# A change to a kernel

A Trainium2 kernel in Tile for eight cores. Each change is traced through the code before it is run; then its result is given, and at the end why.

## The inputs

From the reference program:

~~~python
D_MODEL = 1024
BATCH = 1
SEQ = 512
DEPTH = 1
HEAD_DIM = 64
RMS_EPS = 1e-6
DSWA_PATTERNS = ((128, 1), (512, 4), (2048, 16))
DSWA_HEADS_PER_GROUP = 4
DSWA_HEADS = len(DSWA_PATTERNS) * DSWA_HEADS_PER_GROUP
DSWA_BLOCK = 128
A_WIDTH = DSWA_HEADS * HEAD_DIM
GLA_HEADS = 4
GLA_DK = D_MODEL // 2 // GLA_HEADS
GLA_DV = D_MODEL // GLA_HEADS
GLA_GATE_RANK = 16
GLA_TAU = 16.0
GLA_CHUNK = 64
DSA_HEADS = 12
IDX_HEADS = 8
IDX_DIM = 64
IDX_TOPK = 256
DSA_QBLOCK = 128
REL_BUCKETS = 32
REL_MAX_DIST = 2048
N_BIAS_HEADS = DSWA_HEADS + DSA_HEADS
D_FF = -(-8 * D_MODEL // (3 * 256)) * 256
PLE_DIM = 256
_IN_WIDTHS = (
    A_WIDTH, A_WIDTH, A_WIDTH,
    GLA_HEADS * GLA_DK, GLA_HEADS * GLA_DK,
    GLA_HEADS * GLA_DV, GLA_HEADS * GLA_DV, GLA_GATE_RANK,
    DSA_HEADS * HEAD_DIM, HEAD_DIM, HEAD_DIM,
    IDX_HEADS * IDX_DIM, IDX_DIM, IDX_HEADS,
)
N_IN = sum(_IN_WIDTHS)
kernel_name = "hybrid_dswa_gla_dsa_gated_block"
_drawn_inputs = setup_float32
def setup_float32(seed: int = 0) -> dict:
    key = jax.random.key(0)
    ks = iter(jax.random.split(key, 32))
    def nrm(shape, scale):
        return jax.random.normal(next(ks), shape, jnp.float32) * scale
    def gain(shape):
        return 1.0 + nrm(shape, 0.05)
    D = D_MODEL
    return {
        "x": nrm((BATCH, SEQ, D), 1.0),
        "p": nrm((DEPTH, BATCH, SEQ, PLE_DIM), 1.0),
        "rel_bias": nrm((REL_BUCKETS, N_BIAS_HEADS), 0.2),
        "norm_mix": gain((DEPTH, D)),
        "w_in": nrm((DEPTH, D, N_IN), D ** -0.5),
        "qn_a": gain((DEPTH, HEAD_DIM)),
        "kn_a": gain((DEPTH, HEAD_DIM)),
        "qn_c": gain((DEPTH, HEAD_DIM)),
        "kn_c": gain((DEPTH, HEAD_DIM)),
        "w_alpha2": nrm((DEPTH, GLA_GATE_RANK, GLA_HEADS * GLA_DK), GLA_GATE_RANK ** -0.5),
        "b_alpha": nrm((DEPTH, GLA_HEADS * GLA_DK), 0.1),
        "gla_norm": gain((DEPTH, GLA_DV)),
        "w_out_a": nrm((DEPTH, DSWA_HEADS_PER_GROUP * HEAD_DIM, D), (DSWA_HEADS_PER_GROUP * HEAD_DIM) ** -0.5),
        "w_out_b": nrm((DEPTH, GLA_HEADS * GLA_DV, D), (GLA_HEADS * GLA_DV) ** -0.5),
        "w_out_c": nrm((DEPTH, DSA_HEADS * HEAD_DIM, D), (DSA_HEADS * HEAD_DIM) ** -0.5),
        "w_gate": nrm((DEPTH, D, 3 * D), D ** -0.5),
        "b_gate": nrm((DEPTH, 3 * D), 0.1),
        "w_o": nrm((DEPTH, D, D), D ** -0.5),
        "norm_ffn": gain((DEPTH, D)),
        "w_ffn_gate": nrm((DEPTH, D, D_FF), D ** -0.5),
        "w_ffn_up": nrm((DEPTH, D, D_FF), D ** -0.5),
        "w_ffn_down": nrm((DEPTH, D_FF, D), D_FF ** -0.5),
        "norm_ple": gain((DEPTH, D)),
        "w_ple_gate": nrm((DEPTH, D, D), D ** -0.5),
        "w_ple_proj": nrm((DEPTH, PLE_DIM, D), PLE_DIM ** -0.5),
    }
def setup_float32(seed=0):
    import zlib
    import numpy as np
    out = dict(_drawn_inputs(seed))
    spreads = {}
    factors = {'qn_a': 8.0,
     'kn_a': 8.0,
     'qn_c': 8.0,
     'kn_c': 8.0,
     'b_alpha': 3.862,
     'gla_norm': 3.583,
     'b_gate': 4.271,
     'norm_ple': 22.812,
     'rel_bias': 4.822}
    for name, (base, spread) in spreads.items():
        noise = np.random.default_rng([zlib.crc32(name.encode()), seed]).standard_normal(out[name].shape)
        drawn = base * np.exp(spread * noise) if base else spread * noise
        out[name] = __import__('jax').numpy.asarray(drawn.astype(out[name].dtype))
    for name, factor in factors.items():
        out[name] = (out[name] * factor).astype(out[name].dtype)
    return out
def setup_inputs():
    return {k: jnp.asarray(v).astype(jnp.bfloat16) for k, v in setup_float32(0).items()}
~~~

## The kernel

This version passes the check below. Parts that the changes do not touch are left out, as marked.

~~~python
import math
import ml_dtypes
import numpy as np
import concourse.bass as bass
from concourse import mybir
BF = mybir.dt.bfloat16
F32 = mybir.dt.float32
AF = mybir.ActivationFunctionType
ALU = mybir.AluOpType
AX = mybir.AxisListType
NEG = -1e30
GROUPS = [list(range(8))]
EPS = 1e-6
# ... lines 14 to 24 left out
TW = 2112
# ... lines 26 to 41 left out
def kernel(tc, ins, outs):
    nc = tc.nc
    out = outs[0]
    V, S, P, T, Y = nc.vector, nc.scalar, nc.gpsimd, nc.tensor, nc.sync
# ... lines 46 to 63 left out
    with contextlib.ExitStack() as es:
        W = es.enter_context(tc.tile_pool(name="w", bufs=1))
        R8 = es.enter_context(tc.tile_pool(name="r8", bufs=8))
        R = es.enter_context(tc.tile_pool(name="r", bufs=2))
        PS = es.enter_context(tc.tile_pool(name="ps", bufs=6, space=bass.MemoryType.PSUM))
        PT = es.enter_context(tc.tile_pool(name="pt", bufs=2, space=bass.MemoryType.PSUM))
# ... lines 70 to 78 left out
        def at(shape, name, dt=BF):
            if name in B1:
                return R8.tile(shape, dt, name=name, tag="b1")
            if name in B2:
                return R.tile(shape, dt, name=name, tag="rst")
            return W.tile(shape, dt, name=name, tag=TAGS.get(name, name))
        def ps(name="ps"):
            return PS.tile([128, 512], F32, name=name, tag="ps")
        def pst(name="pst"):
            return PT.tile([128, 1024], BF, name=name, tag="pt")
        def psq_(name):
            return PT.tile([128, 512], F32, name=name, tag="pt")
        dma_log = []
        hold = []
        def wdma(out, in_):
            d = Y.dma_start(out=out, in_=in_)
            for e in hold:
                tc.add_manual_dep(d.ins, e.ins.name, mybir.DependencyInfo(mybir.DependencyClass.Sync, mybir.DependencyReason.DATA), reason="behind the exchange")
            size = 1
            for n in out.shape:
                size *= n
            dma_log.append((d, size))
            ahead = 0
            for e, sz in reversed(dma_log[:-1]):
                ahead += sz
                if ahead >= 4 * 65536 * 2:
                    tc.add_manual_dep(d.ins, e.ins.name, mybir.DependencyInfo(mybir.DependencyClass.Sync, mybir.DependencyReason.DATA), reason="bounded queue")
                    break
        xo = wt([64, 1024], "xo")
        Y.dma_start(out=xo[:], in_=x_d[bass.ds(pid * 64, 64), :])
        cst = wt([128, 384], "cst")
        S.dma_start(out=cst[:], in_=c_cst[:, :])
        idb, jb, gm = cst[:, 0:128], cst[:, 128:256], cst[:, 256:384]
        gcol = wt([128, 3, 8], "gcol")
        S.dma_start(out=gcol[:, 0, :], in_=bass.AP(ins["norm_mix"], 0, [[1, 128], [128, 8]]))
        wc = wt([128, 8, 1480], "wc")
        wc_src = w_in[:, 5392:6872].rearrange("(k p) n -> p k n", p=128)
        for c0, c1 in ((1408, 1480), (896, 1408), (768, 896)):
            Y.dma_start(out=wc[:, :, c0:c1], in_=wc_src[:, :, c0:c1])
        wal = wt([128, 8, 16], "wal")
        Y.dma_start(out=wal[:], in_=w_in[:, 5376:5392].rearrange("(k p) n -> p k n", p=128))
        cm = wt([128, 256], "cm")
        for hf in range(2):
            Y.dma_start(out=cm[64 * hf:64 * hf + 64, :], in_=bass.AP(c_cm, 448 - 64 * pid + 256 * hf, [[1, 64], [1, 256]]))
        oh = wt([33, TW], "oh")
        Y.dma_start(out=oh[:, TC0:TC1], in_=c_g0[:, bass.ds(2 - 2 * pp, 1022)])
        Y.dma_start(out=oh[:, TC1:TCC], in_=c_g12[:, :])
        Y.dma_start(out=oh[:, TCC:TW], in_=c_cc[:, bass.ds(448 - 64 * pid, 578)])
        rb = wt([33, 16], "rb")
        V.memset(rb[:], 0.0)
        colb = wt([128, 16], "colb")
        V.memset(colb[:], 0.0)
        V.memset(rb[32:33, :], 1.0)
        Y.dma_start(out=rb[0:32, 0:3], in_=ins["rel_bias"][:, 0:12].rearrange("b (g h) -> b g h", h=4)[:, :, bass.ds(hh, 1)].rearrange("b g o -> b (g o)"))
        Y.dma_start(out=rb[0:32, 3:15], in_=ins["rel_bias"][:, 12:24])
        wa2 = wt([16, 128], "wa2")
        Y.dma_start(out=wa2[:], in_=ins["w_alpha2"][0][:, bass.ds(hh * 128, 128)])
        wab = wt([128, 8704], "wab")
        wb = wab[:, 0:4096].rearrange("p (j k n) -> p j k n", j=4, k=8)
# ... lines 138 to 145 stand in the diff
                wdma(tile_[:, k:k + step], v[:, k:k + step])
        ones = wt([128, 128], "ones")
        P.memset(ones[:], 1.0)
        onesf = wt([64, 128], "onesf", F32)
        P.memset(onesf[:], 1.0)
        mhalf = wt([128, 1], "mhalf", F32)
        P.memset(mhalf[:], -0.5)
# ... lines 153 to 155 left out
        iif = wt([128, 64], "iif", F32)
        P.tensor_copy(iif[0:64, :], idb[0:64, 0:64])
        P.tensor_copy(iif[64:128, :], idb[64:128, 64:128])
# ... lines 159 to 161 left out
        P.tensor_scalar(out=id2[:], in0=idb[:], scalar1=2.0, scalar2=None, op0=ALU.mult)
        iib = wt([128, 2, 128], "iib")
        P.memset(iib[:], 0.0)
        jj = wt([64, 128], "jj", F32)
        def rsqrt(out_ap, in_ap, n, scale, parts, eng=None):
            tmp = R.tile([128, 16], F32, name="rsm", tag="rsm")
            if eng is None:
                S.activation(tmp[0:parts, 0:n], in_ap, AF.Copy, scale=scale)
                P.tensor_scalar(out=tmp[0:parts, 0:n], in0=tmp[0:parts, 0:n], scalar1=EPS, scalar2=None, op0=ALU.add)
                P.tensor_tensor(out=out_ap, in0=tmp[0:parts, 0:n], in1=mhalf[0:parts, :].to_broadcast([parts, n]), op=ALU.pow)
            else:
                eng.tensor_scalar(out=tmp[0:parts, 0:n], in0=in_ap, scalar1=scale, scalar2=EPS, op0=ALU.mult, op1=ALU.add)
                P.tensor_tensor(out=out_ap, in0=tmp[0:parts, 0:n], in1=mhalf[0:parts, :].to_broadcast([parts, n]), op=ALU.pow)
        def row_bcast(rs, n, name, eng=None):
            dg = R.tile([64, 4, 64], F32, name="dg_" + name, tag="dg")
            (eng or P).tensor_tensor(out=dg[:, 0:n, :], in0=iif[0:64, :].unsqueeze(1).to_broadcast([64, n, 64]), in1=rs.unsqueeze(2).to_broadcast([64, n, 64]), op=ALU.mult)
            pb = ps("pbc_" + name)
            T.matmul(pb[:, 0:64 * n], onesf[:], dg[:, 0:n, :], start=True, stop=True)
            return pb
# ... lines 181 to 191 left out
        for h in range(2):
            sl = slice(4 * h, 4 * h + 4)
# ... lines 194 to 197 left out
        for h in range(2):
            sl = slice(4 * h, 4 * h + 4)
# ... lines 200 to 209 left out
        def proj_own(dst, col0, m, rev=True):
# ... lines 211 to 222 left out
        V.tensor_tensor(out=ikf[:], in0=pki[:, 0:64], in1=rsbI[:], op=ALU.mult)
        mI = at([128, 2, 64], "mI")
        V.tensor_copy(mI[:, 0, :], ikf[:])
        V.tensor_tensor(out=mI[:, 1, :], in0=ikf[:], in1=mI[:, 0, :], op=ALU.subtract)
        xgn = xgf[:, :, ::-1]
        uo1 = at([128, 8, 64], "uo1")
        V.tensor_tensor(out=uo1[:], in0=xgn, in1=rsbI[:].unsqueeze(1).to_broadcast([128, 8, 64]), op=ALU.mult)
        rs2 = at([64, 1], "rs2", F32)
        V.scalar_tensor_tensor(out=rs2[:], in0=rso[:], scalar=1.0 / 64, in1=rso[:], op0=ALU.mult, op1=ALU.mult)
# ... lines 232 to 235 left out
        for k in range(8):
            for s in range(2):
                for e in range(2):
                    T.matmul(pw[64 * e:64 * e + 64, 0:8], uo[:, k, s, :], wc[:, k, 1472:1480], start=(k == 0 and s == 0), stop=(k == 7 and s == 1))
# ... lines 240 to 246 left out
        uG = at([128, 8, 8, 64], "uG")
        alT = at([16, 8, 64], "alT")
        iqn = at([128, 2, 256], "iqn")
        S.copy(iqn[:, 0, :], pq[:, 0:256])
        V.tensor_tensor(out=iqn[:, 1, :], in0=pq[:, 0:256], in1=iqn[:, 0, :], op=ALU.subtract)
# ... lines 252 to 256 left out
        iws = at([128, 4], "iws", F32)
        for e in range(2):
            V.tensor_copy(iws[64 * e:64 * e + 64, :], pw[64 * e:64 * e + 64, 0:8].rearrange("p (t e) -> p t e", e=2)[:, :, e])
        rsr = at([128, 2], "rsr", F32)
        V.tensor_copy(rsr[:, 0:1], prr[:, 0:1])
        V.scalar_tensor_tensor(out=rsr[:, 1:2], in0=rsr[:, 0:1], scalar=1.0 / 64, in1=rsr[:, 0:1], op0=ALU.mult, op1=ALU.mult)
        uTR = at([128, 8, 768], "uTR")
        uT = uTR[:, :, 0:512]
        uR = uTR[:, :, 512:768].rearrange("p k (f t) -> p k f t", f=2)
        colf = wt([128, 16], "colf", F32)
        nba = at([128, 1], "nba", F32)
        with tc.collective(replica_groups=GROUPS, shared_outs=[ika[:], uG[:], alT[:]], sems=3) as cc:
            sems = cc.sems
            incs = [cc.remote_dma_broadcast_einops(ika[:].rearrange("p r s c -> p r (s c)"), mI[:].rearrange("p s c -> p (s c)"), remote_sem=sems[0], repeat="R p f -> S p R f"),
                    cc.remote_dma_broadcast_einops(uG[:].rearrange("p r k c -> p r (k c)"), uo1[:].rearrange("p k c -> p (k c)"), remote_sem=sems[1], repeat="R p f -> S p R f")]
            col(ins["qn_c"], 0, 0, 0, two, 128)
            incs.append(cc.remote_dma_broadcast_einops(alT[:], alo[:], remote_sem=sems[2], repeat="R p f -> S p R f"))
# ... lines 274 to 289 stand in the diff
        pk = ps("pk")
        proj_hi(pk[0:64, 0:64], 768, 64, rev=False)
        proj_hi(pk[0:64, 64:128], 832, 64, rev=False)
        tabs = at([16, TW], "tabs")
        def table(j, pb):
# ... lines 295 to 309 stand in the diff
        sqk = at([64, 64], "sqk")
# ... lines 311 to 328 stand in the diff
        def top(r0, r1, *between):
            between = list(between)
            for r in range(r0, r1):
                V.max(vals[:, 8 * r + 1:8 * r + 9], cur[0])
                if between:
                    between.pop(0)()
                if r < 15:
                    nxt = work[:, r % 2, :]
                    V.match_replace(out=nxt, in_to_replace=vals[:, 8 * r + 1:8 * r + 9], in_values=cur[0], imm_value=-3e38)
                    cur[0] = nxt
                if between:
# ... lines 340 to 362 stand in the diff
        wa_src = w_in[:, 0:2304].rearrange("(k p) (t s) -> p k t s", p=128, s=256)
        def load_wa(d, t):
            wdma(wa[:, :, d, :], wa_src[:, :, t, bass.ds(hh * 64, 64)])
# ... lines 366 to 383 stand in the diff
            for g in range(2):
                Y.dma_start(out=biasA[:, r, 512 + 128 * g:640 + 128 * g], in_=tab_ap((1 + g) * TW + TC1 + 256 * g, [[1, 128], [1, 128]]))
        wg = wt([128, 8, 384], "wg")
        wg_src = ins["w_gate"][0][:, bass.ds(pid * 384, 384)].rearrange("(k p) n -> p k n", p=128)
        for k in range(0, 8, 2):
            wdma(wg[:, k:k + 2], wg_src[:, k:k + 2])
        Y.dma_start(out=colb[:, 7:10], in_=bass.AP(ins["b_gate"], pid * 384, [[1, 128], [128, 3]]))
        Y.dma_start(out=gcol[:, 1, :], in_=bass.AP(ins["norm_ffn"], 0, [[1, 128], [128, 8]]))
        Y.dma_start(out=gcol[:, 2, :], in_=bass.AP(ins["norm_ple"], 0, [[1, 128], [128, 8]]))
# ... lines 393 to 417 stand in the diff
        en = bpack[:, 4, :]
        S.activation(en, bcum, AF.Exp, scale=1.0 / 16)
        S.activation(ep, bcum, AF.Exp, scale=-1.0 / 16)
        top(7, 8)
        kin = at([128, 512], "kin")
        qin = at([128, 512], "qin")
# ... lines 424 to 448 stand in the diff
                sl = slice(64 * e, 64 * e + 64)
                T.matmul(psq[sl, t:t + 1], sqq[sl, t * 64:(t + 1) * 64], ones[sl, 0:1], start=True, stop=True)
# ... lines 451 to 480 stand in the diff
        stb = at([128, 7, 128], "stb")
        def st_step(n):
            a, b = n // 2, n % 2
            if n == 0:
# ... lines 485 to 509 stand in the diff
        rG = at([128, 8, 3, 64], "rG")
# ... lines 511 to 518 stand in the diff
        def add_C(t):
            P.tensor_tensor(out=LC[:, t, :], in0=LC[:, t, :], in1=biasC[:, t, :], op=ALU.add)
        def logits_C(t):
            pl = psq_("plC")
            T.matmul(pl[:], qT2[:, t, :, :], kT, start=True, stop=True)
            S.activation(LC[:, t, :], pl[:], AF.Copy, scale=rsq[:, t:t + 1])
# ... lines 525 to 564 stand in the diff
        woc = wt([128, 6, 1024], "woc")
        wload(woc, ins["w_out_c"][0], 6, 2)
        woa = wt([128, 2, 1024], "woa")
        wload(woa, ins["w_out_a"][0], 2, 2)
        po = wt([64, 256], "po")
        Y.dma_start(out=po[:], in_=ins["p"][0][0][bass.ds(pid * 64, 64), :])
        oC = at([128, 6, 64], "oC")
        nmC = at([128, 6], "nmC", F32)
# ... lines 573 to 579 stand in the diff
            if t % 3 == 0:
                poCs[t // 3] = ps("poC")
            poC = poCs[t // 3]
            pt = pst("pt_pC")
            for j in range(4):
                T.transpose(pt[:, j * 128:(j + 1) * 128], pCs[t][:, j * 128:(j + 1) * 128], idb[:])
            pTC = R.tile([128, 512], BF, name="pTC", tag="pTC")
            cp(pTC[:], pt[:, 0:512])
            return lambda: [T.matmul(poC[:, (t % 3) * 64:(t % 3) * 64 + 64], pTC[:, j * 128:(j + 1) * 128], vC[:, j, :], start=(j == 0), stop=(j == 3)) for j in range(4)]
        oCrs = {}
        def c_fin(g):
            gs = slice(3 * g, 3 * g + 3)
# ... lines 592 to 594 left out
            V.tensor_tensor(out=oCrs[g][:], in0=poCs[g][:, 0:192].rearrange("p (t d) -> p t d", t=3), in1=lr[:].unsqueeze(2).to_broadcast([128, 3, 64]), op=ALU.mult)
        def c_tr(g):
            gs = slice(3 * g, 3 * g + 3)
            pt = pst("pt_oC")
            for t in range(3):
                T.transpose(pt[0:64, t * 128:(t + 1) * 128], oCrs[g][:, t, :], idb[:])
            ptv = pt[0:64, 0:384].rearrange("p (t e q) -> p t e q", t=3, e=2)
            V.tensor_copy(oC[0:64, gs, :], ptv[:, :, 0, ::-1])
            S.copy(oC[64:128, gs, :], ptv[:, :, 1, ::-1])
        mG = at([128, 8, 3, 64], "mG")
        pgts = {}
        def gate_mm(j, k0, k1):
            if j not in pgts:
                pgts[j] = ps("pgate")
            for k in range(k0, k1):
                T.matmul(pgts[j][:], wg[:, k, 128 * j:128 * j + 128], uG[:, :, k, :], start=(k == 0), stop=(k == 7))
        def gate_fin(j):
            S.activation(mG[:, :, j, :], pgts[j][:].rearrange("p (s c) -> p s c", s=8), AF.Tanh, bias=colf[:, 7 + j:8 + j], scale=0.5)
# ... lines 613 to 616 left out
        def a_soft(r):
            pg0 = pg0s[r]
            L = R.tile([128, 768], F32, name="LA", tag="LA")
            nm = R.tile([128, 2], F32, name="nmA", tag="nmA")
            V.tensor_tensor_reduce(out=L[:, 0:512], in0=pg0[:], in1=biasA[:, r, 0:512], scale=-1.0, scalar=3e38, op0=ALU.add, op1=ALU.min, accum_out=nm[:, 0:1])
            V.tensor_tensor_reduce(out=L[:, 512:768], in0=pg12[:, r * 256:(r + 1) * 256], in1=biasA[:, r, 512:768], scale=-1.0, scalar=nm[:, 0:1], op0=ALU.add, op1=ALU.min, accum_out=nm[:, 1:2])
            pAx = at([128, 768], "pAx%d" % r)
            S.activation(pAx[:], L[:], AF.Exp, bias=nm[:, 1:2], scale=-1.0, accum_out=lA[:, r:r + 1])
            pAs.append(pAx)
        def a_out(r, cp):
            pt = pst("pt_pA")
            for j in range(6):
                T.transpose(pt[:, j * 128:(j + 1) * 128], pAs[r][:, j * 128:(j + 1) * 128], idb[:])
            pTA = R.tile([128, 768], BF, name="pTA", tag="pTA")
            cp(pTA[:], pt[:, 0:768])
            vi = [0, 1, 2, 3, 4 + 2 * r, 5 + 2 * r]
            return lambda: [T.matmul(poA[:, r * 64:r * 64 + 64], pTA[:, j * 128:(j + 1) * 128], vA[:, vi[j], :], start=(j == 0), stop=(j == 5)) for j in range(6)]
# ... lines 634 to 639 left out
                    T.matmul(pys[j][:, f * 64:(f + 1) * 64], w_[:, k, f * 128:(f + 1) * 128], o_[:, k, :], start=(k == 0), stop=(k == kn - 1))
        def y_gate(j):
            g = at([128, 8, 64], "yg%d" % j)
            for h in range(2):
# ... lines 644 to 653 stand in the diff
            for i, n, m_ in ((1, 2, jb), (2, 3, idb), (3, 4, idb)):
                T.transpose(ptq[64:128, 256 * i + r * 128:256 * i + 128 + r * 128], nA[:, 5 * r + n, :], m_[:])
# ... lines 656 to 664 stand in the diff
        V.tensor_scalar(out=qkB[:], in0=ptk[0:64, 0:512], scalar1=colf[0:64, 3:4], scalar2=None, op0=ALU.mult)
        poT = ps("poT")
        for a in range(4):
            T.matmul(poT[:, a * 128:(a + 1) * 128], vB[:, a, :], attT[:, a, :], start=True, stop=False)
            for b in range(2):
# ... lines 670 to 678 stand in the diff
            T.matmul(pg0s[r][:], qkA[0:64, r * 128:(r + 1) * 128], qkB[:], start=True, stop=True)
        a_log(0)
        pg12 = ps("pg12")
        for r in range(2):
            rs_ = slice(r * 128, r * 128 + 128)
# ... lines 684 to 739 stand in the diff
        gate_fin(2)
        incG = cc.remote_dma_broadcast_einops(rG[:].rearrange("p s j c -> p s (j c)"), mG[:].rearrange("p s j c -> p s (j c)"), remote_sem=semG, rearrange="R p S f -> S p R f")
        o5()
        c_tr(0)
# ... lines 744 to 746 left out
        V.tensor_reduce(out=ssB[:], in_=rBv[0:64, :, :, 64:66], axis=AX.XY, op=ALU.add)
# ... lines 748 to 750 left out
        dgB = R.tile([64, 4, 64], F32, name="dg_B", tag="dg")
        V.tensor_tensor(out=dgB[:], in0=iif[0:64, :].unsqueeze(1).to_broadcast([64, 4, 64]), in1=rsB[:].unsqueeze(2).to_broadcast([64, 4, 64]), op=ALU.mult)
        c_tr(1)
        pbB = ps("pbc_B")
        T.matmul(pbB[:, 0:256], onesf[:], dgB[:], start=True, stop=True)
# ... lines 756 to 769 left out
        wdma(wfd[0:96, 2, :], ins["w_ffn_down"][0][bass.ds(pid * 352 + 256, 96), :])
# ... lines 771 to 779 left out
        V.tensor_tensor(out=GAB[:], in0=yga[:], in1=ygb[:], op=ALU.add)
        GT = at([128, 8, 64], "GT")
        ygc = at([128, 8, 64], "yg2")
        for h in range(2):
            pyc = ps("pyc")
            sl = slice(4 * h, 4 * h + 4)
# ... lines 786 to 793 left out
        for k0 in (0, 4):
# ... lines 795 to 798 left out
        def row_stats(sq, nm_, scale, fill=None):
# ... lines 800 to 808 left out
            pb = ps("pbc_" + nm_)
# ... lines 810 to 820 left out
        with tc.collective(replica_groups=GROUPS, shared_outs=[fT[0], fT[1], rsbA[:]], sems=3) as cc:
            sems = cc.sems
            incs = []
            for h in range(2):
                sl = slice(4 * h, 4 * h + 4)
# ... lines 826 to 828 left out
                incs.append(cc.remote_dma_broadcast_einops(fT[h].rearrange("p s k c -> p s (k c)"), fo[:, sl].rearrange("p k c -> p (k c)"), remote_sem=sems[h], repeat="R p f -> S p R f"))
# ... lines 830 to 832 left out
            pb = row_stats(sqf, "f", 0.5, lambda: warm(5))
            rsm = at([128, 64], "rsmf", F32)
            V.tensor_copy(rsm[:], pb[:, 0:64])
            incs.append(cc.remote_dma_broadcast_einops(rsbA[:], rsm[:], remote_sem=sems[2], repeat="R p f -> S p R f"))
# ... lines 837 to 878 left out
        with tc.collective(replica_groups=GROUPS, shared_outs=[mrD[:, 1, 512 * a:512 * b] for a, b in pieces], sems=3) as cc:
            sems = cc.sems
            incs = []
            for i, (a, b) in enumerate(pieces):
# ... lines 883 to 892 left out
                incs.append(cc.remote_dma_broadcast_einops(rDs[i].rearrange(flat), mDs[i].rearrange(flat), remote_sem=sems[i], rearrange="R p S f -> S p R f"))
            pt = pst("pt_p")
# ... lines 895 to 944 left out
        with tc.collective(replica_groups=GROUPS, shared_outs=[oAll[:, 1024 * a:1024 * b] for a, b in outs_], sems=3) as cc:
            sems = cc.sems
            incs = []
            for i, (a, b) in enumerate(outs_):
# ... lines 949 to 953 left out
                pt = pst("pt_o")
# ... lines 955 to 957 left out
                incs.append(cc.remote_dma_broadcast_einops(oAs[i], oR[:, 128 * a:128 * b], remote_sem=sems[i], repeat="R p f -> S p R f"))
# ... lines 959 to 962 left out
~~~

## The check

Each version is built for the chip and then run in the instruction-level simulator with its race detector on. The run must end, and the outputs must be finite and agree with the reference within bounds. A version can fail by a data race, a semaphore race, a deadlock, NaN or inf, wrong values, a read of memory that it has not written, or a refusal by the build. The simulator fills memory that was never written with NaN and refuses most reads of bytes that still belong to an earlier tile. Tile gives a tile its slot at its first write; tiles of one tag take their slots in the order in which the code first writes them, while other ready work may be reordered; a deadlock over slots is found when the kernel is built. The race detector takes semaphore waits and drains, with what follows from them, as order. Queue order serves between TensorE's matmuls and transposes, except in the row-tile case below; on another engine it does not order a compute instruction's write after an earlier compute instruction's read, whatever the distance. It also counts as data races, when nothing orders them, two engines on one PSUM bank and 32-partition quadrant, reads included; two matmuls from different row tiles of one tiling mode into one bank and quadrant; and two Pool instructions in which different Q7 cores both read or both write the same 16 partitions, the cores being counted from each operand's start partition. A wait on an engine's compute instruction covers its earlier compute instructions. Most reads of SBUF or PSUM bytes last written under another tensor's name are refused, padding included.

## Change 1, to the kernel above

~~~diff
--- before.py
+++ after.py
@@ -138,8 +138,6 @@
         wa = wab[:, 4096:8704].rearrange("p (k t s) -> p k t s", k=8, t=9)
         for j, off in enumerate([hh * 128 + 2304, hh * 128 + 2816, hh * 256 + pp * 128 + 3328, hh * 256 + pp * 128 + 4352]):
             wdma(wb[:, j], w_in[:, bass.ds(off, 128)].rearrange("(k p) n -> p k n", p=128))
-        for k in range(0, 8, 4):
-            wdma(wc[:, k:k + 4, 0:768], wc_src[:, k:k + 4, 0:768])
         def wload(tile_, src, kk_, step):
             v = src.rearrange("(k p) n -> p k n", p=128)
             for k in range(0, kk_, step):
@@ -274,16 +272,19 @@
             for i, t_ in enumerate([ika, uG, alT]):
                 cc.wait_inc(sems[i], incs[i], acquire=[t_[:]])
         acc = at([128, 2, 512], "acc", F32)
+        iifw = at([128, 4, 64], "iifw", F32)
+        V.tensor_tensor(out=iifw[:], in0=iif[:].unsqueeze(1).to_broadcast([128, 4, 64]), in1=iws[:].unsqueeze(2).to_broadcast([128, 4, 64]), op=ALU.mult)
+        rls = []
         for t in range(4):
             pi = ps("pidx")
             for s in range(2):
                 T.matmul(pi[:], iqs[:, t, :, :], ika[:, :, s, :], start=(s == 0), stop=(s == 1))
-            rl = R.tile([128, 512], F32, name="rl", tag="LA")
-            S.activation(rl[:], pi[:], AF.Relu)
-            if t == 0:
-                V.tensor_scalar(out=acc[:, 0, :], in0=rl[:], scalar1=iws[:, 0:1], scalar2=None, op0=ALU.mult)
+            rl = acc[:, t, :] if t < 2 else R.tile([128, 512], F32, name="rl", tag="LA")[:]
+            if t % 2 == 0:
+                S.activation(rl, pi[:], AF.Relu)
             else:
-                V.scalar_tensor_tensor(out=acc[:, t % 2, :], in0=rl[:], scalar=iws[:, t:t + 1], in1=acc[:, (t + 1) % 2, :], op0=ALU.mult, op1=ALU.add)
+                V.tensor_scalar(out=rl, in0=pi[:], scalar1=0.0, scalar2=None, op0=ALU.max)
+            rls.append(rl)
         def proj_hi(dst, col0, m, rev=True):
             for k in range(8):
                 T.matmul(dst, wc[:, k, col0:col0 + m], uo[:, k, 0, :] if rev else uo[:, k, 0, ::-1], start=(k == 0), stop=(k == 7))
@@ -295,15 +296,10 @@
             n = min(512, TW - 512 * j)
             T.matmul(pb[0:16, 0:n], rb[:], oh[:, 512 * j:512 * j + n], start=True, stop=True)
             S.copy(tabs[:, 512 * j:512 * j + n], pb[0:16, 0:n])
-        for j in range(3):
-            table(j, ps("pb"))
         pss_ = ps("pscore")
-        pbq = ps("pbq")
-        def proj_q(k0, k1):
-            for k in range(k0, k1):
-                T.matmul(pbq[:], wb[:, 0, k, :], uG[:, :, k, :], start=(k == 0), stop=(k == 7))
-        for hf in range(2):
-            T.matmul(pss_[64 * hf:64 * hf + 64, 0:256], iif[:], acc[:, 1, 256 * hf:256 * hf + 256], start=True, stop=True)
+        for t in range(4):
+            for hf in range(2):
+                T.matmul(pss_[64 * hf:64 * hf + 64, 0:256], iifw[:, t, :], rls[t][:, 256 * hf:256 * hf + 256], start=(t == 0), stop=(t == 3))
         score = at([128, 256], "score", F32)
         V.tensor_tensor(out=score[:], in0=pss_[:, 0:256], in1=cm[:], op=ALU.add)
         mk = at([64, 128], "mk")
@@ -311,18 +307,25 @@
         S.activation(sqk[:], pk[0:64, 0:64], AF.Square)
         pssk = psq_("pssk")
         T.matmul(pssk[0:64, 0:1], sqk[:], ones[0:64, 0:1], start=True, stop=True)
+        pbq = ps("pbq")
+        def proj_q(k0, k1):
+            for k in range(k0, k1):
+                T.matmul(pbq[:], wb[:, 0, k, :], uG[:, :, k, :], start=(k == 0), stop=(k == 7))
         def copy_uT(k):
             P.tensor_copy(uT[:, k:k + 2, :].rearrange("p k (r c) -> p k r c", r=8), uG[:, :, k:k + 2, :].rearrange("p r k c -> p k r c"))
-        rsk = at([64, 1], "rsk", F32)
-        copy_uT(0)
         P.tensor_copy(colf[:, 6:7], colb[:, 6:7])
         P.tensor_scalar(out=nba[:], in0=colb[:, 6:7], scalar1=-1.0, scalar2=None, op0=ALU.mult)
         P.tensor_copy(colf[:, 1:2], colb[:, 1:2])
+        P.tensor_scalar(out=colf[:, 0:1], in0=colb[:, 0:1], scalar1=0.125, scalar2=None, op0=ALU.mult)
+        rsk = at([64, 1], "rsk", F32)
+        copy_uT(0)
         rsqrt(rsk[:], pssk[0:64, 0:1], 1, rs2[:, 0:1], 64)
         P.tensor_tensor(out=rsk[:], in0=rsk[:], in1=rso[:], op=ALU.mult)
         dgk = R.tile([64, 4, 64], F32, name="dg_k", tag="dg")
         P.tensor_tensor(out=dgk[:, 0:1, :], in0=iif[0:64, :].unsqueeze(1).to_broadcast([64, 1, 64]), in1=rsk[:].unsqueeze(2).to_broadcast([64, 1, 64]), op=ALU.mult)
         copy_uT(2)
+        kg = at([64, 64], "kg", F32)
+        S.activation(kg[:], pk[0:64, 0:64], AF.Copy, scale=colf[0:64, 1:2])
         vals = at([128, 129], "vals", F32)
         work = at([128, 2, 256], "work", F32)
         cur = [score[:]]
@@ -340,23 +343,19 @@
                     between.pop(0)()
         top(0, 1, lambda: V.memset(vals[:, 0:1], 3e38), lambda: V.tensor_tensor(out=mk[:, 64:128], in0=pk[0:64, 64:128], in1=rsbI[0:64, :], op=ALU.mult))
         proj_q(0, 4)
-        kg = at([64, 64], "kg", F32)
-        S.activation(kg[:], pk[0:64, 0:64], AF.Copy, scale=colf[0:64, 1:2])
         pz = ps("pz")
         T.matmul(pz[:], wa2[:], alT[:].rearrange("p r c -> p (r c)"), start=True, stop=True)
-        zab = bpack_ab = None
         bpack = at([128, 5, 512], "bpack", F32)
         zab = bpack[:, 0, :]
+        zmn = bpack[:, 1, :]
         S.activation(zab, pz[:], AF.Abs, bias=colf[:, 6:7])
         S.activation(zab, zab, AF.Exp, scale=-1.0)
-        zmn = bpack[:, 1, :]
         S.activation(zmn, pz[:], AF.Relu, bias=nba[:, 0:1], scale=-1.0)
         proj_q(4, 8)
-        for j in range(3, 5):
-            table(j, psq_("pb"))
         S.activation(zab, zab, AF.Ln, bias=1.0)
+        pbk_ = psq_("pbc_k")
+        T.matmul(pbk_[:, 0:64], onesf[:], dgk[:, 0:1, :], start=True, stop=True)
         tabd = DR.tile([16, TW], BF, name="tabd")
-        Y.dma_start(out=tabd[:], in_=tabs[:])
         td = tabd[:]
         def tab_ap(off, dims):
             return bass.AP(td.tensor, off + td.offset, dims)
@@ -366,18 +365,19 @@
         def ycol(src, off, dst_p, c, dims, n):
             Y.dma_start(out=colb[dst_p:dst_p + n, c:c + 1], in_=bass.AP(src, off, dims + [[1, 1]]))
         wa_order = list(enumerate([0, 1, 2, 5, 4, 7, 8, 3, 6]))
-        for d, t in wa_order[:4]:
+        for d, t in wa_order[:7]:
+            load_wa(d, t)
+        for k in range(0, 8, 4):
+            wdma(wc[:, k:k + 4, 0:768], wc_src[:, k:k + 4, 0:768])
+        for d, t in wa_order[7:]:
             load_wa(d, t)
         ycol(ins["qn_a"], 0, 0, 2, two, 128)
         ycol(ins["kn_a"], 0, 0, 3, two, 128)
         ycol(ins["gla_norm"], pp * 128, 0, 5, [[1, 128]], 128)
-        for d, t in wa_order[4:7]:
-            load_wa(d, t)
+        Y.dma_start(out=tabd[:], in_=tabs[:])
         biasC = at([128, 6, 512], "biasC")
         for e in range(2):
             Y.dma_start(out=biasC[64 * e:64 * e + 64], in_=tab_ap((3 + e) * TW + TCC, [[1, 64], [2 * TW, 6], [1, 512]]))
-        for d, t in wa_order[7:]:
-            load_wa(d, t)
         biasA = at([128, 2, 768], "biasA")
         for r in range(2):
             Y.dma_start(out=biasA[:, r, 0:512], in_=tab_ap(TC0 + 1 - r, [[4, 128], [1, 512]]))
@@ -393,25 +393,26 @@
         def proj_all(dst, lhs):
             for k in range(8):
                 T.matmul(dst, lhs(k), uG[:, :, k, :], start=(k == 0), stop=(k == 7))
-        pbk_ = psq_("pbc_k")
-        T.matmul(pbk_[:, 0:64], onesf[:], dgk[:, 0:1, :], start=True, stop=True)
         pbk = ps("pbk")
         proj_all(pbk[:], lambda k: wb[:, 1, k, :])
+        for j in range(2):
+            table(j, psq_("pb"))
         pr = ps("pbr")
         proj_all(pr[:], lambda k: wb[:, 3, k, :])
-        top(1, 4)
+        for j in range(2, 5):
+            table(j, psq_("pb"))
+        top(1, 5)
         V.tensor_tensor(out=mk[:, 0:64], in0=pbk_[0:64, 0:64], in1=kg[:], op=ALU.mult)
         kva = at([64, 8, 128], "kva")
         copy_uT(4)
+        copy_uT(6)
         cmk = tc.collective(replica_groups=GROUPS, shared_outs=[kva[:]], sems=1)
         cck = cmk.__enter__()
         (semk,) = cck.sems
         inck = cck.remote_dma_broadcast_einops(kva[:], mk[:], remote_sem=semk, repeat="R p f -> S p R f")
         P.tensor_tensor(out=zmn, in0=zmn, in1=zab, op=ALU.add)
-        copy_uT(6)
-        P.tensor_scalar(out=colf[:, 0:1], in0=colb[:, 0:1], scalar1=0.125, scalar2=None, op0=ALU.mult)
         P.tensor_copy(uR, uT.rearrange("p k (t f) -> p k f t", f=4)[:, :, bass.ds(gpp * 2, 2), :])
-        top(4, 7)
+        top(5, 7)
         bcum = bpack[:, 2, :]
         V.tensor_tensor_scan(out=bcum, data0=scm[:], data1=zmn, initial=0.0, op0=ALU.mult, op1=ALU.add)
         ep = bpack[:, 3, :]
@@ -424,25 +425,81 @@
         V.tensor_tensor(out=kin[:], in0=pbk[:], in1=en, op=ALU.mult)
         top(8, 9)
         V.scalar_tensor_tensor(out=qin[:], in0=pbq[:], scalar=128 ** -0.5, in1=ep, op0=ALU.mult, op1=ALU.mult)
-        top(9, 12)
+        top(9, 13)
         vB = at([128, 4, 128], "vB")
         pv = ps("pbv")
         for a in range(4):
             for k in range(8):
                 T.matmul(pv[:, a * 128:(a + 1) * 128], uT[:, k, a * 128:(a + 1) * 128], wb[:, 2, k, :], start=(k == 0), stop=(k == 7))
-        pcq = ps("pcq")
-        for t in range(6):
-            proj_hi(pcq[:, t * 64:(t + 1) * 64], t * 128, 128)
         th = bpack[:, 2, :]
         S.activation(th, pr[:], AF.Tanh, scale=0.5)
         S.copy(vB[:], pv[:].rearrange("p (a d) -> p a d", a=4))
-        sqq = at([128, 384], "sqq")
-        S.activation(sqq[:], pcq[:, 0:384], AF.Square)
+        prb = at([128, 512], "prb")
+        S.copy(prb[:], pr[:])
         kend = at([128, 8, 64], "kend")
         P.tensor_tensor(out=kend[:], in0=kin[:].rearrange("p (n c) -> p n c", n=8), in1=ep[:, 63::64].unsqueeze(2).to_broadcast([128, 8, 64]), op=ALU.mult)
+        P.tensor_scalar(out=colf[:, 2:3], in0=colb[:, 2:3], scalar1=0.125, scalar2=None, op0=ALU.mult)
+        P.tensor_copy(colf[:, 3:4], colb[:, 3:4])
+        P.tensor_scalar(out=colf[:, 5:6], in0=colb[:, 5:6], scalar1=0.5, scalar2=None, op0=ALU.mult)
+        pA = [ps("pA0"), None]
+        sqA = at([128, 14, 64], "sqA")
+        vA = at([128, 8, 64], "vA")
+        ssA = at([128, 14], "ssA", F32)
+        rA = at([128, 14], "rA", F32)
+        nA = at([128, 14, 64], "nA")
+        def proj_A(r, d0, d1):
+            for k in range(8):
+                T.matmul(pA[r][:, 64 * d0:64 * d1], uR[:, k, r, :], wa[:, k, d0:d1, :], start=(k == 0), stop=(k == 7))
+        def sq_A(r):
+            S.activation(sqA[:, 5 * r:5 * r + 5, :], pA[r][:, 0:320].rearrange("p (t d) -> p t d", t=5), AF.Square)
+            S.copy(vA[:, 4 + 2 * r:6 + 2 * r, :], pA[r][:, 320:448].rearrange("p (t d) -> p t d", t=2))
+        def norm_A(t0, t1, tmp):
+            n = t1 - t0
+            P.tensor_tensor(out=rA[:, t0:t1], in0=tmp[:, 0:n], in1=mhalf[:].to_broadcast([128, n]), op=ALU.pow)
+        def ssum_A(t0, t1):
+            n = t1 - t0
+            V.tensor_reduce(out=ssA[:, t0:t1], in_=sqA[:, t0:t1], axis=AX.X, op=ALU.add)
+            tmp = R.tile([128, 16], F32, name="rsm", tag="rsm")
+            V.tensor_scalar(out=tmp[:, 0:n], in0=ssA[:, t0:t1], scalar1=1.0 / 64, scalar2=EPS, op0=ALU.mult, op1=ALU.add)
+            norm_A(t0, t1, tmp)
+        def nrm(r):
+            V.tensor_tensor(out=nA[:, 5 * r:5 * r + 5, :], in0=pA[r][:, 0:320].rearrange("p (t d) -> p t d", t=5), in1=rA[:, 5 * r:5 * r + 5].unsqueeze(2).to_broadcast([128, 5, 64]), op=ALU.mult)
+        proj_A(0, 0, 7)
         patt = ps("patt")
         for a in range(4):
             T.matmul(patt[:, a * 128:(a + 1) * 128], kin[:, a * 128:(a + 1) * 128], qin[:, a * 128:(a + 1) * 128], start=True, stop=True)
+        pA[1] = ps("pA1")
+        proj_A(1, 0, 7)
+        kendT = at([128, 4, 128], "kendT")
+        pt = pst("pt_ke")
+        for a in range(4):
+            T.transpose(pt[:, a * 128:(a + 1) * 128], kend[:, 2 * a:2 * a + 2, :], idb[:])
+        sq_A(0)
+        S.copy(kendT[:], pt[:, 0:512].rearrange("p (a d) -> p a d", a=4))
+        attT = at([128, 4, 128], "attT")
+        S.copy(attT[:], patt[:].rearrange("p (a d) -> p a d", a=4))
+        sq_A(1)
+        S.activation(th, th, AF.Copy, bias=1.0)
+        pcq = psq_("pcq")
+        for t in range(6):
+            proj_hi(pcq[:, t * 64:(t + 1) * 64], t * 128, 128)
+        pkv = [ps("pkv0"), ps("pkv1")]
+        for n in range(7):
+            a, b = n // 2, n % 2
+            T.matmul(pkv[b][:, a * 128:(a + 1) * 128], kendT[64 * b:64 * b + 64, a, :], vB[64 * b:64 * b + 64, a, :], start=True, stop=True)
+        sqq = at([128, 384], "sqq")
+        S.activation(sqq[:], pcq[:, 0:384], AF.Square)
+        qT2 = at([64, 6, 2, 64], "qT2")
+        for e in range(2):
+            sl = slice(64 * e, 64 * e + 64)
+            S.activation(qT2[:, :, e, :], pcq[sl, 0:384].rearrange("p (t q) -> p t q", t=6), AF.Copy, scale=colf[sl, 0:1])
+        P.tensor_tensor(out=attT[:], in0=attT[:], in1=gm[:].unsqueeze(1).to_broadcast([128, 4, 128]), op=ALU.mult)
+        pA4 = ps("pA4")
+        pA4v = pA4[:].rearrange("p (a t d) -> p a t d", a=4, t=2)
+        def proj_A4(a):
+            for k in range(8):
+                T.matmul(pA4[:, a * 128:(a + 1) * 128], uT[:, k, a * 128:(a + 1) * 128], wa[:, k, 7:9, :], start=(k == 0), stop=(k == 7))
+        proj_A4(0)
         psq = psq_("pssq")
         for t in range(6):
             for e in range(2):
@@ -451,30 +508,15 @@
         rsq = at([128, 6], "rsq", F32)
         rsm_q = R.tile([128, 16], F32, name="rsm", tag="rsm")
         S.activation(rsm_q[:, 0:6], psq[:, 0:6], AF.Copy, scale=rsr[:, 1:2])
-        qT2 = at([64, 6, 2, 64], "qT2")
-        for e in range(2):
-            sl = slice(64 * e, 64 * e + 64)
-            S.activation(qT2[:, :, e, :], pcq[sl, 0:384].rearrange("p (t q) -> p t q", t=6), AF.Copy, scale=colf[sl, 0:1])
-        kendT = at([128, 4, 128], "kendT")
-        pt = pst("pt_ke")
-        for a in range(4):
-            T.transpose(pt[:, a * 128:(a + 1) * 128], kend[:, 2 * a:2 * a + 2, :], idb[:])
-        S.copy(kendT[:], pt[:, 0:512].rearrange("p (a d) -> p a d", a=4))
-        attT = at([128, 4, 128], "attT")
-        S.copy(attT[:], patt[:].rearrange("p (a d) -> p a d", a=4))
+        for a in range(1, 4):
+            proj_A4(a)
+        ssum_A(0, 10)
         P.tensor_scalar(out=rsm_q[:, 0:6], in0=rsm_q[:, 0:6], scalar1=EPS, scalar2=None, op0=ALU.add)
         P.tensor_tensor(out=rsq[:], in0=rsm_q[:, 0:6], in1=mhalf[:].to_broadcast([128, 6]), op=ALU.pow)
         P.tensor_scalar(out=rsq[:], in0=rsq[:], scalar1=rsr[:, 0:1], scalar2=None, op0=ALU.mult)
-        P.tensor_tensor(out=attT[:], in0=attT[:], in1=gm[:].unsqueeze(1).to_broadcast([128, 4, 128]), op=ALU.mult)
-        pkv = [ps("pkv0"), ps("pkv1")]
-        for n in range(7):
-            a, b = n // 2, n % 2
-            T.matmul(pkv[b][:, a * 128:(a + 1) * 128], kendT[64 * b:64 * b + 64, a, :], vB[64 * b:64 * b + 64, a, :], start=True, stop=True)
-        prb = at([128, 512], "prb")
-        S.copy(prb[:], pr[:])
-        S.activation(th, th, AF.Copy, bias=1.0)
+        S.activation(sqA[:, 10:14, :], pA4v[:, :, 0, :], AF.Square)
+        S.copy(vA[:, 0:4, :], pA4v[:, :, 1, :])
         sr = bpack[:, 4, :]
-        P.tensor_tensor(out=sr, in0=th, in1=prb[:], op=ALU.mult)
         cck.wait_inc(semk, inck, acquire=[kva[:]])
         cmk.__exit__(None, None, None)
         stf = bpack[:, 0:2, :].rearrange("p a c -> p (a c)")[:, 0:896].rearrange("p (n d) -> p n d", n=7)
@@ -485,25 +527,7 @@
                 V.tensor_copy(stf[:, 0, :], pkv[0][:, 0:128])
             else:
                 V.scalar_tensor_tensor(out=stf[:, n, :], in0=stf[:, n - 1, :], scalar=ep[:, 64 * n + 63:64 * n + 64], in1=pkv[b][:, a * 128:(a + 1) * 128], op0=ALU.mult, op1=ALU.add)
-        top(12, 16, *[lambda n=n: st_step(n) for n in range(7)])
-        P.tensor_scalar(out=colf[:, 2:3], in0=colb[:, 2:3], scalar1=0.125, scalar2=None, op0=ALU.mult)
-        P.tensor_copy(colf[:, 3:4], colb[:, 3:4])
-        P.tensor_scalar(out=colf[:, 5:6], in0=colb[:, 5:6], scalar1=0.5, scalar2=None, op0=ALU.mult)
-        pA = [ps("pA0"), ps("pA1")]
-        sqA = at([128, 14, 64], "sqA")
-        vA = at([128, 8, 64], "vA")
-        ssA = at([128, 14], "ssA", F32)
-        rA = at([128, 14], "rA", F32)
-        nA = at([128, 14, 64], "nA")
-        def proj_A(r, d0, d1):
-            for k in range(8):
-                T.matmul(pA[r][:, 64 * d0:64 * d1], uR[:, k, r, :], wa[:, k, d0:d1, :], start=(k == 0), stop=(k == 7))
-        def norm_A(t0, t1):
-            n = t1 - t0
-            V.tensor_reduce(out=ssA[:, t0:t1], in_=sqA[:, t0:t1], axis=AX.X, op=ALU.add)
-            tmp = R.tile([128, 16], F32, name="rsm", tag="rsm")
-            V.tensor_scalar(out=tmp[:, 0:n], in0=ssA[:, t0:t1], scalar1=1.0 / 64, scalar2=EPS, op0=ALU.mult, op1=ALU.add)
-            P.tensor_tensor(out=rA[:, t0:t1], in0=tmp[:, 0:n], in1=mhalf[:].to_broadcast([128, n]), op=ALU.pow)
+        top(13, 16, lambda: st_step(0), lambda: st_step(1), lambda: nrm(0), lambda: st_step(2), lambda: nrm(1))
         mB = at([128, 8, 66], "mB")
         sqo = at([128, 512], "sqo")
         rB = at([128, 8, 66], "rB")
@@ -511,8 +535,6 @@
         rcA = at([64, 8, 32], "rcA")
         mA = at([64, 8, 2, 16], "mA")
         P.memset(mB[64:128, :, 64:66], 0.0)
-        proj_A(0, 0, 4)
-        proj_A(1, 0, 4)
         kT = kva[:, :, 0:64]
         LC = at([128, 6, 512], "LC", F32)
         vC = at([128, 4, 64], "vC")
@@ -525,40 +547,32 @@
             add_C(t)
         logits_C(0)
         logits_C(1)
+        P.tensor_tensor(out=sr, in0=th, in1=prb[:], op=ALU.mult)
+        oth = at([128, 129], "oth", F32)
+        V.tensor_copy(oth[0:64, :], vals[64:128, :])
+        V.tensor_copy(oth[64:128, :], vals[0:64, :])
+        st_step(3)
+        mn = at([128, 129], "mn", F32)
+        V.tensor_tensor(out=mn[:], in0=vals[:], in1=oth[:, 128::-1], op=ALU.min)
+        st_step(4)
+        thr = at([128, 1], "thr", F32)
+        V.tensor_reduce(out=thr[:], in_=mn[:], axis=AX.X, op=ALU.max)
+        st_step(5)
+        selm = at([128, 256], "selm")
+        V.tensor_scalar(out=selm[:], in0=score[:], scalar1=thr[:, 0:1], scalar2=NEG, op0=ALU.is_lt, op1=ALU.mult)
+        st_step(6)
+        pm = ps("pmask")
+        for hf in range(2):
+            T.matmul(pm[:, 256 * hf:256 * hf + 256], iib[:, hf, :], selm[:], start=True, stop=True)
+        pmS = at([128, 512], "pmS")
+        S.copy(pmS[:], pm[:])
+        ssum_A(10, 14)
         logits_C(2)
-        for r in range(2):
-            proj_A(r, 4, 7)
-            S.activation(sqA[:, 5 * r:5 * r + 5, :], pA[r][:, 0:320].rearrange("p (t d) -> p t d", t=5), AF.Square)
-            S.copy(vA[:, 4 + 2 * r:6 + 2 * r, :], pA[r][:, 320:448].rearrange("p (t d) -> p t d", t=2))
-        logits_C(3)
         pt = pst("pt_v")
         for a in range(8):
             pb_ = 64 * (a % 2)
             T.transpose(pt[pb_:pb_ + 64, (a // 2) * 64:(a // 2) * 64 + 64], kva[:, a, 64:128], idb[0:64, 0:64])
         S.copy(vC[:], pt[:, 0:256].rearrange("p (a d) -> p a d", a=4))
-        pA4 = ps("pA4")
-        pA4v = pA4[:].rearrange("p (a t d) -> p a t d", a=4, t=2)
-        def proj_A4(a):
-            for k in range(8):
-                T.matmul(pA4[:, a * 128:(a + 1) * 128], uT[:, k, a * 128:(a + 1) * 128], wa[:, k, 7:9, :], start=(k == 0), stop=(k == 7))
-        proj_A4(0)
-        oth = at([128, 129], "oth", F32)
-        V.tensor_copy(oth[0:64, :], vals[64:128, :])
-        V.tensor_copy(oth[64:128, :], vals[0:64, :])
-        mn = at([128, 129], "mn", F32)
-        V.tensor_tensor(out=mn[:], in0=vals[:], in1=oth[:, 128::-1], op=ALU.min)
-        thr = at([128, 1], "thr", F32)
-        V.tensor_reduce(out=thr[:], in_=mn[:], axis=AX.X, op=ALU.max)
-        selm = at([128, 256], "selm")
-        V.tensor_scalar(out=selm[:], in0=score[:], scalar1=thr[:, 0:1], scalar2=NEG, op0=ALU.is_lt, op1=ALU.mult)
-        norm_A(0, 10)
-        pm = ps("pmask")
-        for hf in range(2):
-            T.matmul(pm[:, 256 * hf:256 * hf + 256], iib[:, hf, :], selm[:], start=True, stop=True)
-        for a in range(1, 4):
-            proj_A4(a)
-        S.activation(sqA[:, 10:14, :], pA4v[:, :, 0, :], AF.Square)
-        S.copy(vA[:, 0:4, :], pA4v[:, :, 1, :])
         S.copy(stb[:], stf)
         wob = wt([128, 8, 1024], "wob")
         wload(wob, ins["w_out_b"][0], 8, 2)
@@ -573,7 +587,7 @@
         lC = at([128, 6], "lC", F32)
         pCs, poCs = {}, {}
         def c_soft(t):
-            V.tensor_tensor_reduce(out=LC[:, t, :], in0=LC[:, t, :], in1=pm[:], scale=-1.0, scalar=3e38, op0=ALU.add, op1=ALU.min, accum_out=nmC[:, t:t + 1])
+            V.tensor_tensor_reduce(out=LC[:, t, :], in0=LC[:, t, :], in1=pmS[:], scale=-1.0, scalar=3e38, op0=ALU.add, op1=ALU.min, accum_out=nmC[:, t:t + 1])
             pCs[t] = biasC[:, t, :]
             S.activation(pCs[t], LC[:, t, :], AF.Exp, bias=nmC[:, t:t + 1], scale=-1.0, accum_out=lC[:, t:t + 1])
         def c_out(t, cp):
@@ -644,10 +658,7 @@
                 V.scalar_tensor_tensor(out=g[:, 4 * h:4 * h + 4], in0=rGv[:, 8 * j + 4 * h:8 * j + 4 * h + 4, :], scalar=1.0, in1=pys[j][:, 256 * h:256 * h + 256].rearrange("p (s c) -> p s c", s=4), op0=ALU.add, op1=ALU.mult)
             return g
         c_soft(0)
-        for r in range(2):
-            V.tensor_tensor(out=nA[:, 5 * r:5 * r + 5, :], in0=pA[r][:, 0:320].rearrange("p (t d) -> p t d", t=5), in1=rA[:, 5 * r:5 * r + 5].unsqueeze(2).to_broadcast([128, 5, 64]), op=ALU.mult)
-        norm_A(10, 14)
-        gate_mm(0, 0, 2)
+        gate_mm(0, 0, 3)
         ptq = pst("pt_aq")
         for r in range(2):
             T.transpose(ptq[:, r * 128:(r + 1) * 128], nA[:, 5 * r:5 * r + 2, :], jb[:])
@@ -656,9 +667,9 @@
         S.activation(qkA[:, 0:256], ptq[:, 0:256], AF.Copy, scale=colf[:, 2:3])
         S.activation(qkA[64:128, 256:512], ptq[64:128, 256:512], AF.Copy, scale=colf[64:128, 2:3])
         S.activation(qkA[64:128, 512:1024], ptq[64:128, 512:1024], AF.Copy, scale=colf[64:128, 3:4])
+        V.tensor_tensor(out=nA[:, 10:14, :], in0=pA4v[:, :, 0, :], in1=rA[:, 10:14].unsqueeze(2).to_broadcast([128, 4, 64]), op=ALU.mult)
         c_soft(1)
-        V.tensor_tensor(out=nA[:, 10:14, :], in0=pA4v[:, :, 0, :], in1=rA[:, 10:14].unsqueeze(2).to_broadcast([128, 4, 64]), op=ALU.mult)
-        gate_mm(0, 2, 4)
+        gate_mm(0, 3, 5)
         ptk = pst("pt_ak")
         for a in range(4):
             T.transpose(ptk[0:64, a * 128:(a + 1) * 128], nA[:, 10 + a, :], idb[:])
@@ -670,9 +681,7 @@
                 n = 2 * a + b
                 if n >= 1:
                     T.matmul(poT[:, n * 64:(n + 1) * 64], stb[:, n - 1, :], qin[:, n * 64:(n + 1) * 64], start=False, stop=(b == 1))
-        S.activation(sqo[:], poT[:], AF.Square)
-        c_soft(2)
-        o0 = c_out(0, V.tensor_copy)
+        gate_mm(0, 5, 8)
         pg0s = {}
         def a_log(r):
             pg0s[r] = ps("pg0")
@@ -684,56 +693,61 @@
             T.matmul(pg12[:, r * 256:r * 256 + 128], qkA[64:128, rs_], qkA[64:128, 768 + r * 128:896 + r * 128], start=True, stop=True)
             T.matmul(pg12[:, r * 256 + 128:r * 256 + 256], qkA[64:128, 256 + r * 128:384 + r * 128], qkA[64:128, 512 + r * 128:640 + r * 128], start=True, stop=True)
         a_log(1)
+        o0 = c_out(0, V.tensor_copy)
         a_soft(0)
+        S.activation(sqo[:], poT[:], AF.Square)
+        logits_C(3)
+        gate_mm(1, 0, 2)
         o0()
-        logits_C(4)
         a_soft(1)
         pso = psq_("psso")
         for s in range(8):
             T.matmul(pso[0:64, s:s + 1], sqo[:, 64 * s:64 * s + 64], ones[:, 0:1], start=True, stop=True)
-        gate_mm(0, 4, 6)
+        logits_C(4)
         V.tensor_copy(mB[0:64, :, 64], pso[0:64, 0:8])
         V.tensor_tensor(out=mB[0:64, :, 65], in0=pso[0:64, 0:8], in1=mB[0:64, :, 64], op=ALU.subtract)
         V.scalar_tensor_tensor(out=mB[:, :, 0:64], in0=poT[:].rearrange("p (s c) -> p s c", s=8), scalar=colf[:, 5:6], in1=sr.rearrange("p (s c) -> p s c", s=8), op0=ALU.mult, op1=ALU.mult)
+        P.tensor_scalar(out=colf[:, 7:10], in0=colb[:, 7:10], scalar1=0.5, scalar2=None, op0=ALU.mult)
         cm_ = tc.collective(replica_groups=GROUPS, shared_outs=[rB[:], rG[:], rcA[:]], sems=3)
         cc = cm_.__enter__()
         semB, semG, semA = cc.sems
         incB = cc.remote_dma_broadcast_einops(rB[:], mB[:], remote_sem=semB, rearrange="R p S f -> S p R f")
-        P.tensor_scalar(out=colf[:, 7:10], in0=colb[:, 7:10], scalar1=0.5, scalar2=None, op0=ALU.mult)
-        logits_C(5)
-        gate_mm(0, 6, 8)
+        c_soft(2)
+        gate_mm(1, 2, 4)
+        x0 = a_out(0, S.copy)
         poA = ps("poA")
-        x0 = a_out(0, S.copy)
-        c_soft(3)
+        gate_fin(0)
         o1 = c_out(1, V.tensor_copy)
-        gate_fin(0)
         x0()
+        gate_mm(1, 4, 5)
         x1 = a_out(1, V.tensor_copy)
         o1()
-        gate_mm(1, 0, 2)
+        c_soft(3)
+        logits_C(5)
+        gate_mm(1, 5, 6)
         x1()
-        c_soft(4)
         lrA = at([128, 2], "lrA", F32)
         V.reciprocal(lrA[:], lA[:])
         oAr = at([128, 2, 64], "oAr")
         V.tensor_tensor(out=oAr[:], in0=poA[:, 0:128].rearrange("p (r d) -> p r d", r=2), in1=lrA[:].unsqueeze(2).to_broadcast([128, 2, 64]), op=ALU.mult)
         o2 = c_out(2, V.tensor_copy)
-        gate_mm(1, 2, 4)
         ptoA = pst("pt_oA")
         for r in range(2):
             T.transpose(ptoA[0:64, r * 128:(r + 1) * 128], oAr[:, r, :], jb[:])
         V.tensor_copy(mA[:], ptoA[0:64, 0:256].rearrange("p (r s t) -> p s r t", r=2, s=8))
         incA = cc.remote_dma_broadcast_einops(rcA[:], mA[:].rearrange("p s r t -> p s (r t)"), remote_sem=semA, rearrange="R p S f -> S p R f")
+        c_soft(4)
+        c_soft(5)
         o2()
-        c_soft(5)
+        gate_mm(1, 6, 8)
+        gate_fin(1)
         o3 = c_out(3, V.tensor_copy)
-        gate_mm(1, 4, 8)
-        gate_fin(1)
+        gate_mm(2, 0, 2)
         o3()
         c_fin(0)
-        gate_mm(2, 0, 3)
+        gate_mm(2, 2, 4)
         o4 = c_out(4, V.tensor_copy)
-        gate_mm(2, 3, 6)
+        gate_mm(2, 4, 6)
         o4()
         o5 = c_out(5, V.tensor_copy)
         gate_mm(2, 6, 8)
~~~

### Trace

1. Hunks in order.
- 138: drops the early `wdma(wc[:, k:k + 4, 0:768], ...)`.
- 274: new tile `iifw` [128,4,64] F32. `rl` becomes `acc[:, t, :]` for t<2 and an "LA" tile otherwise. Relu alternates S and V, and the running sum leaves V.
- 295: drops `for j in range(3): table(...)`. The score becomes 8 matmuls into `pss_`. `pbq` moves down.
- 311: `colf` column 0 and `kg` move earlier.
- 340: drops `for j in range(3, 5): table(...)` and the early `tabd` DMA. `pbc_k` moves up.
- 366: weight-load order changes; wc 0:768 is loaded here; the `tabd` DMA stands after the `ycol` calls.
- 393: tables 0–1 and 2–4 are called around `pbr`; the top ranges are redistributed.
- 424 to 525: the A projections, `pcq` (now in the pt pool), `pA4`, the sums, `nrm` and `st_step` are reordered; new tile `pmS`.
- 573 to 684: `c_soft` reads `pmS`; the gate and logits calls are redistributed.

2. Hunk 138/366, wc 0:768. The reader is `proj_hi(pcq[...], t * 128, 128)`, columns 0..767, written far below the new load. `proj_hi(pk..., 768, ...)` and `832` read 768..895, loaded by the `(768, 896)` piece at the top. The printed early reader `wc[:, k, 1472:1480]` lies in the 1408–1480 piece. The body of `proj_own` is left out, so its columns cannot be checked.

3. Hunk 274. `iifw` reads `iif` (Pool copies into both halves) and `iws` (V copies for e=0,1), both earlier. For t=0, S writes acc[:,0]; for t=1, V writes acc[:,1] by max with 0 from PSUM, one PSUM input, which is legal; t=2 and t=3 take the two "LA" slots. Is any rl overwritten before the score reads it? There are four rl and four distinct buffers, so no.
Score matmuls: t=0 hf=0 writes partitions 0–63 with start, hf=1 writes 64–127 with start; t=1..3 accumulate, and t=3 stops. Two groups are open in one bank, but in quadrants {0,1} and {2,3}. The Trainium skill's PSUM page says the clearing by a first matmul covers only the quadrants written, so neither group loses its sum. Algebra: the weight per partition has moved into the stationary diagonal, and the sum over t now happens in PSUM. The values agree.

4. Hunks 295, 340, 366 and 393, the tables. Question: who writes `tabs` before its DMA? The tile is made by `tabs = at([16, TW], "tabs")`. Its only printed writer is `S.copy(tabs[:, 512 * j:512 * j + n], pb[0:16, 0:n])` inside `table(j, pb)`.
Before the change, j=0..2 ran just after the definition and j=3,4 ran before `Y.dma_start(out=tabd[:], in_=tabs[:])`. Both loops are removed.
The new calls are `for j in range(2): table(j, psq_("pb"))`, after `proj_all(pbk[:], ...)`, and `for j in range(2, 5): table(j, psq_("pb"))`, after `pbr`. Both stand in the hunk at 393.
The DMA is in the hunk at 366, after the `ycol` of "gla_norm" and before `biasC = at(...)`. So code order is: `table` defined, `tabs` DMA to `tabd`, `biasC` and `biasA` DMAs from `tabd`, then the wg loads, `def proj_all`, pbk, and only then tables 0 to 4.

5. Can anything unseen or any reordering close this? The lines between the definition of `table` and the new calls are all printed, in the diff or around it; no `table(` and no other write of `tabs` is among them.
Reordering follows the dependences recorded as the code is written. The DMA's read comes first, so the later S copies are ordered after it as write-after-read, not before. A slot comes with the first write, and at the DMA `tabs` has none. All 16 × 2112 bf16 elements the DMA reads are therefore unwritten under that name: NaN fill, or another tile's bytes if the tag is shared. Then `tabd` carries them into `biasC` and `biasA`, which feed `add_C` and `a_soft`. This holds on every schedule and on every core. It is a read of memory never written.

6. Hunk 311 and `kg`: `colf[:, 1:2]` and `colf[:, 0:1]` are written on Pool ahead of `kg` on S and of `qT2`; their sources in `colb` are memset at the start. `col(ins["qn_c"], ...)` is printed earlier; the load of column 1 is in a left-out part.

7. PSUM slots in "ps" (6). At `pbr` the live tiles are at most pk, pscore, pbq, pz, pbk and pbr, which is 6, and the readers of pk, pscore and pz are earlier in code. At `pA4`: pA0, pA1, patt, pkv0, pkv1 and pA4, with patt freed by the attT copy. `pmask` follows `nrm(0)`, `nrm(1)` and `st_step(6)`, so pA0, pA1 and the pkv pair are free. Later, pgate1 is first written after `a_soft(0)` frees the first pg0: pgate0, poT, pg12, the second pg0 and pgate1 make 5, and poC makes 6. No slot cycle shows.
In "pt" (2), `pbc_k` stays live across the five pb tiles; these pass through the other slot one by one, each freed by its S copy.

8. Top and its lambdas. Ranges 0–1, 1–5, 5–7, 7–8, 8–9, 9–13 and 13–16 cover all 16 rounds. In the last call r=13 pops st_step 0 and 1, r=14 pops nrm(0) and st_step(2), r=15 pops nrm(1). All five run; st_step 3..6 follow by hand, before `S.copy(stb[:], stf)`. `nrm` needs rA 0:10, produced by `ssum_A(0, 10)` written above it, after both `sq_A` calls.

9. `pmS` is written by S from pm before the first `c_soft`. bf16 holds 0 and about -1e30, enough for a mask. Gate ranges: gate 0 is 0–3, 3–5, 5–8; gate 1 is 0–2, 2–4, 4–5, 5–6, 6–8; gate 2 is 0–2, 2–4, 4–6, 6–8. Each is complete before its `gate_fin`. `logits_C(3)`, `(4)` and `(5)` each precede the matching `c_soft`. These close.

10. Weighing. One fault is found, certain on every schedule: the `tabd` DMA reads `tabs` ahead of every `table` call. NaN in the logits or wrong bias would only be its consequence, and a refusal at the read itself is met earlier. Slot tags in the left-out TAGS cannot be checked. The forecast is a read of never-written memory at `Y.dma_start(out=tabd[:], in_=tabs[:])`.

Verdict before the run: it reads memory that it has not written, or goes out of bounds (chance of passing: 3 in 100).

### Result

The version read memory that it had not written, or went out of bounds.

~~~text
concourse.bass_interp.WorkerFailure: Worker process crashed during simulation: 1 (exit code 1), 2 (exit code 1), 3 (exit code 1), 4 (exit code 1), 5 (exit code 1), 6 (exit code 1), 7 (exit code 1), 8 (exit code 1)
Worker 1 raised RuntimeError: Attempt to read data for sbuf tensor tabs_430 (id: 54) accessed memory that's uninitialized
(The other workers' errors are in this exception's `raised`, and on stderr.)
~~~

## Trying a fix

Step 4 found this: `tabs_430` is the tile that `Y.dma_start(out=tabd[:], in_=tabs[:])` reads ahead of both `table` loops. The five calls must precede that DMA. Moving them up keeps every reader of `tabd` in place and stays inside the former lifetime of `tabs`.

~~~diff
--- before.py
+++ after.py
@@ -375,4 +375,6 @@
         ycol(ins["kn_a"], 0, 0, 3, two, 128)
         ycol(ins["gla_norm"], pp * 128, 0, 5, [[1, 128]], 128)
+        for j in range(5):
+            table(j, psq_("pb"))
         Y.dma_start(out=tabd[:], in_=tabs[:])
         biasC = at([128, 6, 512], "biasC")
@@ -396,10 +398,6 @@
         pbk = ps("pbk")
         proj_all(pbk[:], lambda k: wb[:, 1, k, :])
-        for j in range(2):
-            table(j, psq_("pb"))
         pr = ps("pbr")
         proj_all(pr[:], lambda k: wb[:, 3, k, :])
-        for j in range(2, 5):
-            table(j, psq_("pb"))
         top(1, 5)
         V.tensor_tensor(out=mk[:, 0:64], in0=pbk_[0:64, 0:64], in1=kg[:], op=ALU.mult)
~~~

Four tables of 512 columns and one of 64 cover all 2112 columns before the DMA. In the two "pt" slots `pbc_k` holds one and the five `pb` tiles pass through the other, each freed by its copy. The failing version was built, so space and the other slots fit. The main risk is a race or wrong value in the reordered parts that the early stop hid; a pass is more likely. Chance of passing: 80 in 100.

The patched version passed the check.

The run confirms that with the five calls ahead of the DMA the whole version passes; the patched version was not run on a chip. The patch cures the fault, since `tabs` is filled before it is copied out. It gives up one part of the change: the tables no longer stand after `pbk` and `pbr` in code. The patched span of `tabs` is not inside its former one, as the text before the run has it: its DMA now stands below the weight loads and the `ycol` calls, later in code than in the kernel before the change. The `tabd` DMA and the `biasC` and `biasA` loads could instead move below the loops, which was not run. No hunk was tested alone.

## Why change 1 failed

The rule comes from the code and the message: a consumer takes the bytes as they stand where it is written, so later copies can only be ordered after the read. Before the change both `table` loops stood ahead of the DMA, and that order in the code was all that protected it.

A chip would be harmed too: the DMA would carry leftover SBUF bytes into `tabd`, then into `biasC` and `biasA`, which are added to the logits (not run).

The trace in hindsight. The forecast was right, by the right cause. Step 4 decided it, by listing the calls of `table` against the place of the `tabs` DMA; step 5 closed the escape through reordering. The patched version moves only the `table` calls, so its pass settles in the simulator the doubts about the score matmuls, the PSUM slots and the late load of wc columns 0 to 767. Step 2 left `proj_own` open and step 6 the load of column 1 of `colb`, both on left-out lines; the pass shows no fault there.

To carry over. When a change moves the calls that fill a staging tile, list every writer and put each against the place in the code of the DMA that reads the tile; a writer moved below that DMA leaves it reading bytes which that writer has not yet filled.
